# SwiGLU gate/up projection: two leading hidden blocks on the plain path instead of one, with slower pacing of the norm statistics and mixed operands

A Trainium2 kernel in Tile, reviewed for correctness before it was run.

## The reference

~~~python
import jax, jax.numpy as jnp
from jax import lax
import numpy as np
D_MODEL = 1024
BATCH = 1
SEQ = 1024
DEPTH = 2
N_MEM = 256
EPS = 1e-6
SC_WIDTH = D_MODEL // 2
SC_GROUPS = 8
CONV_K = 3
POOL_WIDTH = D_MODEL // 2
POOL_WINDOWS = (2, 4, 8, 16)
POOL_GROUP = POOL_WIDTH // len(POOL_WINDOWS)
EVEN_IN = 3 * SC_WIDTH + POOL_WIDTH
EVEN_MIX = SC_WIDTH + POOL_WIDTH
ML_HEADS = 4
ML_HEAD_DIM = 128
ML_WIDTH = ML_HEADS * ML_HEAD_DIM
ML_CHUNK = 64
MLA_HEADS = 8
QK_NOPE = 64
QK_ROPE = 32
V_DIM = 64
Q_LORA = 384
KV_LORA = 256
MLA_WIDTH = MLA_HEADS * V_DIM
Q_BLOCK = 128
ROPE_THETA = 10000.0
ODD_SIZES = (ML_WIDTH, ML_WIDTH, ML_WIDTH, ML_WIDTH, 2 * ML_HEADS, Q_LORA, KV_LORA, QK_ROPE)
ODD_SPLIT = tuple(int(v) for v in np.cumsum(ODD_SIZES)[:-1])
ODD_IN = sum(ODD_SIZES)
ODD_MIX = ML_WIDTH + MLA_WIDTH
XA_HEADS = 4
XA_HEAD_DIM = 128
XA_WIDTH = XA_HEADS * XA_HEAD_DIM
FFN_HIDDEN = ((8 * D_MODEL + 3 * 256 - 1) // (3 * 256)) * 256
N_EVEN = (DEPTH + 1) // 2
N_ODD = DEPTH // 2
kernel_name = 'hybrid_conv_pool_mlstm_mla_trunk'
def rmsnorm(x, g):
    xf = x.astype(jnp.float32)
    y = xf * lax.rsqrt(jnp.mean(xf * xf, axis=-1, keepdims=True) + EPS)
    return (y * g.astype(jnp.float32)).astype(x.dtype)
def causal_dwconv(u, w):
    c = u.shape[-1]
    return lax.conv_general_dilated(u, w[:, None, :].astype(u.dtype), window_strides=(1,),
                                    padding=[(CONV_K - 1, 0)],
                                    dimension_numbers=('NWC', 'WIO', 'NWC'),
                                    feature_group_count=c)
def causal_pool_mixer(u, pool_w, pool_scale):
    B, S, _ = u.shape
    ug = u.reshape(B, S, len(POOL_WINDOWS), POOL_GROUP)
    csum = jnp.cumsum(ug.astype(jnp.float32), axis=1)
    t1 = jnp.arange(1, S + 1)
    means = []
    for gi, w in enumerate(POOL_WINDOWS):
        cg = csum[:, :, gi]
        shifted = jnp.pad(cg, ((0, 0), (w, 0), (0, 0)))[:, :S]
        cnt = jnp.minimum(t1, w).astype(jnp.float32)
        means.append((cg - shifted) / cnt[None, :, None])
    pooled = jnp.stack(means, axis=2).astype(u.dtype)
    y = jnp.einsum('bsgc,gcd->bsgd', pooled - ug, pool_w)
    return y.reshape(B, S, POOL_WIDTH) * pool_scale
def even_mixer(h, w_in, conv_w, pool_w, pool_scale, w_out):
    z = h @ w_in
    g_b, g_c, xa, xb = jnp.split(z, [SC_WIDTH, 2 * SC_WIDTH, 3 * SC_WIDTH], axis=-1)
    ya = g_b * causal_dwconv(g_c * xa, conv_w)
    yb = causal_pool_mixer(xb, pool_w, pool_scale)
    return jnp.concatenate([ya, yb], axis=-1) @ w_out
def mlstm_chunkwise(q, k, v, i_pre, f_pre):
    B, S, H, D = q.shape
    L = ML_CHUNK
    NC = S // L
    def chunk(t):
        return t.reshape(B, NC, L, H, D).transpose(0, 3, 1, 2, 4)
    def chunk_g(t):
        return t.reshape(B, NC, L, H).transpose(0, 3, 1, 2)
    qc, kc, vc = chunk(q), chunk(k) * (D ** -0.5), chunk(v)
    ig = chunk_g(i_pre)
    bcum = jnp.cumsum(chunk_g(jax.nn.log_sigmoid(f_pre)), axis=-1)
    gtot = bcum[..., -1]
    a = gtot[..., None] - bcum + ig
    m_loc = jnp.max(a, axis=-1)
    w_loc = jnp.exp(a - m_loc[..., None])
    C_loc = jnp.einsum('bhcl,bhclv,bhclk->bhcvk', w_loc, vc, kc)
    n_loc = jnp.einsum('bhcl,bhclk->bhck', w_loc, kc)
    def step(carry, xs):
        C, n, m = carry
        g_c, m_l, C_l, n_l = xs
        m_new = jnp.maximum(g_c + m, m_l)
        s_old = jnp.exp(g_c + m - m_new)
        s_new = jnp.exp(m_l - m_new)
        C_new = s_old[..., None, None] * C + s_new[..., None, None] * C_l
        n_new = s_old[..., None] * n + s_new[..., None] * n_l
        return (C_new, n_new, m_new), (C, n, m)
    init = (jnp.zeros((B, H, D, D), jnp.float32), jnp.zeros((B, H, D), jnp.float32),
            jnp.zeros((B, H), jnp.float32))
    xs = (jnp.moveaxis(gtot, 2, 0), jnp.moveaxis(m_loc, 2, 0),
          jnp.moveaxis(C_loc, 2, 0), jnp.moveaxis(n_loc, 2, 0))
    _, (C_prev, n_prev, m_prev) = lax.scan(step, init, xs)
    C_prev = jnp.moveaxis(C_prev, 0, 2)
    n_prev = jnp.moveaxis(n_prev, 0, 2)
    m_prev = jnp.moveaxis(m_prev, 0, 2)
    causal = jnp.tril(jnp.ones((L, L), dtype=bool))
    dmat = jnp.where(causal, bcum[..., :, None] - bcum[..., None, :] + ig[..., None, :], -jnp.inf)
    inter = bcum + m_prev[..., None]
    m_t = jnp.maximum(inter, jnp.max(dmat, axis=-1))
    w_intra = jnp.exp(dmat - m_t[..., None])
    w_inter = jnp.exp(inter - m_t)
    sw = w_intra * jnp.einsum('bhcld,bhcsd->bhcls', qc, kc)
    num = (w_inter[..., None] * jnp.einsum('bhcvk,bhclk->bhclv', C_prev, qc)
           + jnp.einsum('bhcls,bhcsv->bhclv', sw, vc))
    den_raw = w_inter * jnp.einsum('bhck,bhclk->bhcl', n_prev, qc) + jnp.sum(sw, axis=-1)
    den = jnp.maximum(jnp.abs(den_raw), jnp.exp(-m_t))
    hc = num / den[..., None]
    return hc.transpose(0, 2, 3, 1, 4).reshape(B, S, H, D)
def rope_tables(positions):
    half = QK_ROPE // 2
    inv_freq = ROPE_THETA ** (-jnp.arange(half, dtype=jnp.float32) / half)
    ang = positions.astype(jnp.float32)[..., None] * inv_freq
    return jnp.cos(ang)[:, :, None, :], jnp.sin(ang)[:, :, None, :]
def apply_rope(t, cos, sin):
    half = t.shape[-1] // 2
    tf = t.astype(jnp.float32)
    t1, t2 = tf[..., :half], tf[..., half:]
    return jnp.concatenate([t1 * cos - t2 * sin, t1 * sin + t2 * cos], axis=-1).astype(t.dtype)
def mla_attention(q_nope, q_rope, k_nope, k_rope, v):
    B, S, H, _ = q_nope.shape
    nb = S // Q_BLOCK
    scale = (QK_NOPE + QK_ROPE) ** -0.5
    k_idx = jnp.arange(S)
    def to_blocks(t):
        return jnp.moveaxis(t.reshape(B, nb, Q_BLOCK, H, t.shape[-1]), 1, 0)
    def attend_block(args):
        blk, qn, qr = args
        s = (jnp.einsum('bqhd,bkhd->bhqk', qn, k_nope)
             + jnp.einsum('bqhr,bkr->bhqk', qr, k_rope)).astype(jnp.float32) * scale
        q_idx = blk * Q_BLOCK + jnp.arange(Q_BLOCK)
        s = jnp.where(k_idx[None, :] <= q_idx[:, None], s, -jnp.inf)
        p = jax.nn.softmax(s, axis=-1).astype(v.dtype)
        return jnp.einsum('bhqk,bkhd->bqhd', p, v)
    out = lax.map(attend_block, (jnp.arange(nb), to_blocks(q_nope), to_blocks(q_rope)))
    return jnp.moveaxis(out, 0, 1).reshape(B, S, H * V_DIM)
def odd_mixer(h, positions, w_in, gate_bias, ml_norm_g, q_norm_g, kv_norm_g, w_uq, w_ukv, w_out):
    B, S, _ = h.shape
    z = h @ w_in
    q_m, k_m, v_m, o_m, gates, c_q, c_kv, k_r = jnp.split(z, ODD_SPLIT, axis=-1)
    gates = (gates + gate_bias).astype(jnp.float32)
    i_pre, f_pre = gates[..., :ML_HEADS], gates[..., ML_HEADS:]
    hs = (B, S, ML_HEADS, ML_HEAD_DIM)
    hm = mlstm_chunkwise(q_m.reshape(hs).astype(jnp.float32), k_m.reshape(hs).astype(jnp.float32),
                         v_m.reshape(hs).astype(jnp.float32), i_pre, f_pre).astype(h.dtype)
    hm = jax.nn.sigmoid(o_m).reshape(hs) * hm
    hm = rmsnorm(hm, ml_norm_g.reshape(ML_HEADS, ML_HEAD_DIM)).reshape(B, S, ML_WIDTH)
    q = (rmsnorm(c_q, q_norm_g) @ w_uq).reshape(B, S, MLA_HEADS, QK_NOPE + QK_ROPE)
    kv = (rmsnorm(c_kv, kv_norm_g) @ w_ukv).reshape(B, S, MLA_HEADS, QK_NOPE + V_DIM)
    cos, sin = rope_tables(positions)
    q_nope, q_rope = q[..., :QK_NOPE], apply_rope(q[..., QK_NOPE:], cos, sin)
    k_nope, v = kv[..., :QK_NOPE], kv[..., QK_NOPE:]
    k_rope = apply_rope(k_r[:, :, None, :], cos, sin)[:, :, 0]
    ha = mla_attention(q_nope, q_rope, k_nope, k_rope, v)
    return jnp.concatenate([hm, ha], axis=-1) @ w_out
def memory_cross_attention(h, mem_n, wq, wkv, wo):
    B, S, _ = h.shape
    q = (h @ wq).reshape(B, S, XA_HEADS, XA_HEAD_DIM)
    k, v = jnp.split(mem_n @ wkv, 2, axis=-1)
    k = k.reshape(B, N_MEM, XA_HEADS, XA_HEAD_DIM)
    v = v.reshape(B, N_MEM, XA_HEADS, XA_HEAD_DIM)
    s = jnp.einsum('bshd,bmhd->bhsm', q, k).astype(jnp.float32) * (XA_HEAD_DIM ** -0.5)
    p = jax.nn.softmax(s, axis=-1).astype(v.dtype)
    return jnp.einsum('bhsm,bmhd->bshd', p, v).reshape(B, S, XA_WIDTH) @ wo
def swiglu(h, w_gate_up, w_down):
    g, u = jnp.split(h @ w_gate_up, 2, axis=-1)
    return (jax.nn.silu(g) * u) @ w_down
def setup_inputs(seed: int = 0) -> dict:
    key = jax.random.key(seed)
    ks = iter(jax.random.split(key, 40))
    f32 = jnp.float32
    def dense(shape, fan_in):
        return jax.random.normal(next(ks), shape, f32) * (fan_in ** -0.5)
    def gain(shape):
        return 1.0 + 0.05 * jax.random.normal(next(ks), shape, f32)
    x = jax.random.normal(next(ks), (BATCH, SEQ, D_MODEL), f32)
    mem = jax.random.normal(next(ks), (BATCH, N_MEM, D_MODEL), f32)
    offsets = jax.random.randint(next(ks), (BATCH, 1), 0, 1024, dtype=jnp.int32)
    positions = offsets + jnp.arange(SEQ, dtype=jnp.int32)[None, :]
    f_bias = jnp.linspace(3.0, 6.0, ML_HEADS, dtype=f32)[None, :] + 0.1 * jax.random.normal(next(ks), (N_ODD, ML_HEADS), f32)
    i_bias = 0.1 * jax.random.normal(next(ks), (N_ODD, ML_HEADS), f32)
    return {
        'x': x,
        'mem': mem,
        'positions': positions,
        'norm_mix_g': gain((DEPTH, D_MODEL)),
        'norm_xattn_g': gain((DEPTH, D_MODEL)),
        'mem_norm_g': gain((DEPTH, D_MODEL)),
        'xattn_wq': dense((DEPTH, D_MODEL, XA_WIDTH), D_MODEL),
        'xattn_wkv': dense((DEPTH, D_MODEL, 2 * XA_WIDTH), D_MODEL),
        'xattn_wo': dense((DEPTH, XA_WIDTH, D_MODEL), XA_WIDTH),
        'norm_ffn_g': gain((DEPTH, D_MODEL)),
        'ffn_w_gate_up': dense((DEPTH, D_MODEL, 2 * FFN_HIDDEN), D_MODEL),
        'ffn_w_down': dense((DEPTH, FFN_HIDDEN, D_MODEL), FFN_HIDDEN),
        'ev_w_in': dense((N_EVEN, D_MODEL, EVEN_IN), D_MODEL),
        'ev_conv_w': dense((N_EVEN, CONV_K, SC_WIDTH), CONV_K),
        'ev_pool_w': dense((N_EVEN, len(POOL_WINDOWS), POOL_GROUP, POOL_GROUP), POOL_GROUP),
        'ev_pool_scale': 1.0 + 0.1 * jax.random.normal(next(ks), (N_EVEN, POOL_WIDTH), f32),
        'ev_w_out': dense((N_EVEN, EVEN_MIX, D_MODEL), EVEN_MIX),
        'od_w_in': dense((N_ODD, D_MODEL, ODD_IN), D_MODEL),
        'od_gate_bias': jnp.concatenate([i_bias, f_bias], axis=-1),
        'od_ml_norm_g': gain((N_ODD, ML_WIDTH)),
        'od_q_norm_g': gain((N_ODD, Q_LORA)),
        'od_kv_norm_g': gain((N_ODD, KV_LORA)),
        'od_w_uq': dense((N_ODD, Q_LORA, MLA_HEADS * (QK_NOPE + QK_ROPE)), Q_LORA),
        'od_w_ukv': dense((N_ODD, KV_LORA, MLA_HEADS * (QK_NOPE + V_DIM)), KV_LORA),
        'od_w_out': dense((N_ODD, ODD_MIX, D_MODEL), ODD_MIX),
        'final_norm_g': gain((D_MODEL,)),
    }
def reference(x, mem, positions, norm_mix_g, norm_xattn_g, mem_norm_g, xattn_wq, xattn_wkv, xattn_wo,
              norm_ffn_g, ffn_w_gate_up, ffn_w_down, ev_w_in, ev_conv_w, ev_pool_w, ev_pool_scale,
              ev_w_out, od_w_in, od_gate_bias, od_ml_norm_g, od_q_norm_g, od_kv_norm_g, od_w_uq,
              od_w_ukv, od_w_out, final_norm_g):
    for layer in range(DEPTH):
        h = rmsnorm(x, norm_mix_g[layer])
        if layer % 2 == 0:
            e = layer // 2
            mix = even_mixer(h, ev_w_in[e], ev_conv_w[e], ev_pool_w[e], ev_pool_scale[e], ev_w_out[e])
        else:
            o = layer // 2
            mix = odd_mixer(h, positions, od_w_in[o], od_gate_bias[o], od_ml_norm_g[o], od_q_norm_g[o],
                            od_kv_norm_g[o], od_w_uq[o], od_w_ukv[o], od_w_out[o])
        x = x + mix
        mem_n = rmsnorm(mem, mem_norm_g[layer])
        x = x + memory_cross_attention(rmsnorm(x, norm_xattn_g[layer]), mem_n,
                                       xattn_wq[layer], xattn_wkv[layer], xattn_wo[layer])
        x = x + swiglu(rmsnorm(x, norm_ffn_g[layer]), ffn_w_gate_up[layer], ffn_w_down[layer])
    return rmsnorm(x, final_norm_g)
_drawn_inputs = setup_inputs
def setup_inputs(seed=0):
    import zlib
    import numpy as np
    out = dict(_drawn_inputs(seed))
    spreads = {}
    factors = {'norm_xattn_g': 8.0,
     'mem_norm_g': 5.96,
     'od_q_norm_g': 8.0,
     'od_kv_norm_g': 8.0,
     'od_ml_norm_g': 3.325}
    for name, (base, spread) in spreads.items():
        noise = np.random.default_rng([zlib.crc32(name.encode()), seed]).standard_normal(out[name].shape)
        drawn = base * np.exp(spread * noise) if base else spread * noise
        out[name] = __import__('jax').numpy.asarray(drawn.astype(out[name].dtype))
    for name, factor in factors.items():
        out[name] = (out[name] * factor).astype(out[name].dtype)
    return out
~~~

## The kernel before

This version passed the check below.

Parts that the change does not touch are left out, as marked.

~~~python
from collections import deque
from contextlib import ExitStack
import numpy as np
import concourse.bass as bass
import concourse.tile as tile
from concourse import mybir
from concourse.masks import make_identity
F32 = mybir.dt.float32
F32R = mybir.dt.float32r
BF16 = mybir.dt.bfloat16
I32 = mybir.dt.int32
AF = mybir.ActivationFunctionType
ALU = mybir.AluOpType
AX = mybir.AxisListType
PSUM = bass.MemoryType.PSUM
P = 128
T = 1024
D = 1024
KB = D // P
HT = 512
NH = T // HT
NMEM = 256
FFN = 2816
FB = FFN // P
EPS = 1e-6
NEG = -1e30
SCRATCH = 4096
# ... lines 28 to 30 left out
class Threads:
# ... lines 32 to 51 left out
    def run(self):
        while self.live:
            best, soon = None, None
            for t in self.live:
# ... lines 56 to 58 left out
                if at <= self.now:
                    if best is None or t[:2] < best[:2]:
                        best = t
                elif soon is None or at < soon:
                    soon = at
            if best is None:
# ... lines 65 to 87 left out
class Down:
    FORM = (("11", "11", "a", 0, 0, 1), ("12", "21", "b", 0, 0, 1), ("s2", "t2", "a", 0, 1, 1), ("s1", "t1", "c", 1, 1, -1),
            ("s3", "t3", "a", 1, 1, -1), ("s4", "22", "c", 0, 1, 1), ("22", "t4", "a", 1, 0, -1))
    def __init__(self, t, tags, eng=None, sign=1, pace=None):
        self.t, self.tags, self.eng, self.sign, self.pace = t, list(tags), eng or t.nc.vector, sign, pace
# ... lines 93 to 105 left out
    def feed(self, c, i, h, tile):
        if c not in self.ev:
            self.ev[c] = {nm: Event() for nm in ("11", "21", "22", "t1", "t2", "t3", "t4")}
            self.over[c] = Event()
            self.t.th.spawn(self.build(c))
        self.full[c, i, h] = tile
    def build(self, c):
# ... lines 113 to 130 left out
        t.nc.vector.tensor_sub(b11, b11, b12)
        yield from operand("t1", b11)
        b22 = yield from tile(1, 1)
        t.nc.vector.scalar_tensor_tensor(b11, b11, -1.0, b22, op0=ALU.mult, op1=ALU.subtract)
        yield from operand("t2", b11)
        b21 = yield from tile(1, 0)
        yield from operand("21", b21, False)
        t.nc.vector.tensor_sub(b12, b22, b12)
        yield from operand("t3", b12)
        yield from operand("22", b22, False)
        t.nc.vector.scalar_tensor_tensor(b11, b11, -1.0, b21, op0=ALU.mult, op1=ALU.subtract)
        yield from operand("t4", b11)
    def out(self, c):
        t, nc, banks = self.t, self.t.nc, {}
        for w, r, to, i, h, sign in self.FORM:
# ... lines 146 to 150 left out
            for m in range(4):
                new = (to, m) not in banks
                if new:
                    banks[to, m] = t.ps("dn")
                ps = banks[to, m]
                t.mm3(ps, [(hi[:, m, :], lo[:, m, :])], [(rh, rl)], first=new, onto=not new)
                x = t.xT[h][4 * i + m]
                getattr(nc.vector, op)(x, x, ps)
# ... lines 159 to 170 left out
class Trunk:
    D1, D2, D3 = 15000, 6000, 20000
    PARTS = ((0, slice(0, HT)), (1, slice(0, 256)), (1, slice(256, HT)))
    BUFS = {"xg": 32, "g": 20, "o": 8, "p": 7, "pt": 4, "r": 4, "rb": 2}
    RAWS = 5
    def __init__(self, tc, ctx, ins):
        self.tc, self.nc, self.ins = tc, tc.nc, ins
        pool = lambda name, bufs, **kw: ctx.enter_context(tc.tile_pool(name=name, bufs=bufs, **kw))
# ... lines 179 to 188 left out
    def g(self, tag="g", shape=(P, HT), dt=F32, name="g"):
        return self.gp.tile(list(shape), dt, tag=tag, name=name, bufs=self.BUFS[tag])
    def ps(self, name="ps"):
        return self.pp.tile([P, HT], F32, tag="ps", name=name)
    def col(self, n=4, name="c"):
        return self.sp.tile([P, n], F32, tag="c", name=name)
# ... lines 195 to 201 left out
    def tr(self, out, src, k=P):
        self.th.now += 109.0
        self.nc.tensor.transpose(out, src, self.ident[:k, :k])
    def mm3(self, out, lhs, rhs, first=True, last=True, onto=False):
        n = len(lhs)
        for i, ((lh, ll), (rh, rl)) in enumerate(zip(lhs, rhs)):
            self.mm(out, lh, rh, first and i == 0, False, onto)
            self.mm(out, lh, rl, False, False, onto)
            self.mm(out, ll, rh, False, last and i == n - 1, onto)
    def split(self, src, hi, lo, scale=None):
        nc = self.nc
# ... lines 213 to 242 left out
    def fetch(self):
        while self.loads and len(self.raws) + self.held < self.depth:
            src, a, c, fill, more = self.loads.popleft()
            raw = self.wp.tile([P, a, c], F32, tag="wraw", name="wraw", bufs=self.RAWS)
# ... lines 247 to 254 left out
    def split_w(self, raw, eng=None):
        hi = self.wp.tile(list(raw.shape), F32R, tag="whi", name="whi")
        lo = self.wp.tile(list(raw.shape), F32R, tag="wlo", name="wlo")
# ... lines 258 to 260 left out
    def prefetch(self, n=None):
        n = self.ahead if n is None else n
        self.fetch()
        while len(self.ready) < n and self.todo:
            if self.todo[0] is not None:
                if self.pair is None:
                    self.pair = self.pair_blocks(*self.todo[0])
                if next(self.pair, True):
                    self.pair = None
                    self.todo.popleft()
            elif self.raws:
                self.todo.popleft()
                self.split_w(self.raws.popleft()[0])
# ... lines 274 to 276 left out
    def pair_blocks(self, order, eng):
        names, raw, step = deque(("s1", "11", "12", "s3", "22")), {}, {}
        reads = {"s1": 2, "11": 3, "12": 2, "s3": 1, "22": 1}
        def get(nm):
            while nm not in raw:
# ... lines 282 to 290 left out
        def add(nm, place, other):
# ... lines 292 to 295 left out
            emit = step[nm].emit
            step[nm].emit = lambda: (emit(), read({"s2": "11"}.get(other, other)))
        for nm in order:
            tile = get(nm)
            if step.get(nm):
                step[nm].flush()
            self.split_w(tile, eng)
            read({"s2": "11", "s4": "12"}.get(nm, nm))
            if nm == "11":
                add("s2", "11", "s1")
            elif nm == "12":
                add("s4", "12", "s2")
            yield False
    def block(self):
        self.prefetch(1)
        b = self.ready.popleft()
        if self.lend is not None and len(self.raws) <= 2 and len(self.ready) <= 1:
# ... lines 313 to 316 left out
            for tag in self.extra:
                self.spare.setdefault(tag, []).append(self.wp.tile([P, HT], F32R, tag="wraw", name="lent", bufs=self.RAWS))
# ... lines 319 to 331 left out
    def take(self, tag, **kw):
# ... lines 333 to 335 left out
        t = self.gp.tile([P, HT], kw.get("dt", F32), tag=tag, name=kw["name"], bufs=self.BUFS[tag]) if own == tag else \
            self.wp.tile([P, HT], kw.get("dt", F32), tag=own, name=kw["name"])
# ... lines 338 to 392 left out
    def norm_stats(self, N, h, acc, rows=True, delay=None):
# ... lines 394 to 396 left out
        N.col[h] = self.cp.tile([P, 4], F32, tag=f"col{h}", name="ncol", bufs=2)
# ... lines 398 to 407 left out
    def setup(self, N, evacs):
        nc, ins, cp = self.nc, self.ins, self.cp
        self.ident = cp.tile([P, P], F32, tag="ident", name="ident")
        make_identity(nc, self.ident)
        self.ones = cp.tile([P, 1], F32, tag="ones", name="ones")
# ... lines 413 to 415 left out
        self.xT = [[self.xp.tile([P, HT], F32, tag=f"x{h}_{k}", name=f"x{h}_{k}") for k in range(KB)] for h in range(NH)]
# ... lines 417 to 434 left out
        t0 = cp.tile([P, 16], F32, tag="gains0", name="gains0")
        t1 = cp.tile([P, 82], F32, tag="gains1", name="gains1")
        self.gains["mix"] = (t0, 0)
        for name, key in (("xa", "norm_xattn_g"), ("mem", "mem_norm_g"), ("ffn", "norm_ffn_g"), ("final", "final_norm_g"),
# ... lines 439 to 444 left out
            nc.gpsimd.dma_start(out=rows[n:n + m, :], in_=vec.rearrange("(m p) -> m p", p=P))
            self.gains[name] = (t1, n)
            n += m
        ps = self.ps("gps")
        self.tr(ps[:, :16], rows0, 16)
        ready = nc.vector.tensor_copy(t0, ps[:, :16])
        self.consts = cp.tile([P, 2], F32, tag="consts", name="consts")
        nc.gpsimd.dma_start(out=self.consts, in_=ins["consts"])
        self.recip = cp.tile([P, 16], F32, tag="recip", name="recip")
# ... lines 454 to 456 left out
        def turn(h, k):
# ... lines 458 to 460 left out
            hi, lo = self.g("xg", dt=F32R, name="xgh"), self.g("xg", dt=F32R, name="xgl")
            first.append(nc.scalar.activation(hi, ps, AF.Identity, scale=self.gain("mix", k)))
            nc.vector.scalar_tensor_tensor(lo, ps, self.gain("mix", k), hi.bitcast(F32), op0=ALU.mult, op1=ALU.subtract)
            N.xg[h].append((hi, lo))
# ... lines 465 to 468 left out
        def square(h, k):
# ... lines 470 to 472 left out
            else:
                sq = self.g("p", name="sq")
                nc.scalar.activation(sq, self.xT[h][k], AF.Square)
                nc.gpsimd.tensor_add(accs[h], accs[h], sq)
        accs, wb, first = [None, None], [], []
        steps = [(h, k) for h in range(NH) for k in range(KB)]
        for s in steps[:3]:
            turn(*s)
        with self.tc.issue_after(ready.ins), self.tc.issue_after(first[0].ins):
            for _ in range(2):
                wb.append(self.block())
# ... lines 484 to 505 left out
        self.tr(ps[:, :P], rows)
        nc.vector.tensor_copy(t1, ps[:, :82])
        self.neg = cp.tile([P, 2 * KB], F32, tag="neg", name="neg")
        nc.vector.tensor_scalar(self.neg, self.gain("ffn", 0, 2 * KB), -1.0, None, op0=ALU.mult)
# ... lines 510 to 533 left out
    def outproj(self, acts, evs=None, on_half=None, on_quarter=None, part=range(4), on_block=None, sub=False):
# ... lines 535 to 543 left out
        if on_half is None and on_quarter is None:
            for q in part:
                u = self.block()
                for h in range(NH):
# ... lines 548 to 552 left out
                    if h == 0:
                        self.prefetch()
        elif on_half is None:
            for i in range(2):
                u = self.unit()
# ... lines 558 to 715 left out
    LATENT = (("q", 0), ("kv", 0), ("kv", 1), ("q", 1), ("q", 2))
# ... lines 717 to 772 left out
    def gate_columns(self, gt):
        nc, ins = self.nc, self.ins
        ct = lambda name, shape=(P, 4, 8): self.cp.tile(list(shape), F32, tag="ml_" + name, name="ml_" + name)
# ... lines 776 to 778 left out
        self.cap = self.cp.tile([P, P], F32, tag="mask", name="cap")
# ... lines 780 to 829 left out
    def token_proj(self, N, evac):
        banks = [self.ps("tp") for _ in range(4)]
        for u in range(2):
            ws = self.ks(*self.unit())
            for cp in range(4):
                for i in range(2):
                    c = 2 * cp + i
                    h, o = c // 4, (c % 4) * P
                    xs = [(a[:, o:o + P], b[:, o:o + P]) for a, b in N.xg[h][4 * u:4 * u + 4]]
                    self.mm3(banks[cp][:, i * 256:(i + 1) * 256], xs, ws, first=u == 0 and i == 0, last=u == 1 and i == 1)
                    if not i:
                        yield 0
# ... lines 842 to 846 left out
    def mlstm_half(self, hd, h, L):
# ... lines 848 to 871 left out
        S = self.ps("S")
# ... lines 873 to 876 left out
        C = L["C"].get(hd)
        Cs = []
        for c in range(4):
# ... lines 880 to 883 left out
            self.mm(kv[:, 0:129], kw[:, sl[c]], v[2 * h + c // 2][:, c % 2, e, :])
            new = self.cring[:, self.cn % 5, :]
            self.cn += 1
            if C is None:
                nc.vector.tensor_copy(new, kv[:, 0:129])
            else:
                nc.vector.scalar_tensor_tensor(new, C, ex[:, 3, cols[c]:cols[c] + 1], kv[:, 0:129], op0=ALU.mult, op1=ALU.add)
            C = new
        th.give("pt", 1)
# ... lines 893 to 950 left out
    def rope_compact(self):
# ... lines 952 to 978 left out
        self.trig = self.cp.tile([P, 2, P], F32, tag="trig", name="trig")
# ... lines 980 to 1024 left out
    def both_heads(self, src, name, eng):
        first = self.split_g(src, None, "xg", name)
        second = tuple(self.g("xg", (96, HT), F32R, name + part) for part in "hl")
        for a, b in zip(first, second):
            eng.dma_start(out=b[0:64].bitcast(F32), in_=a[64:128].bitcast(F32))
        return first, second
    def odd_mixer(self, N, on_half, mem):
        nc, ins, th = self.nc, self.ins, self.th
        ev = lambda *n: [ev(*n[1:]) for _ in range(n[0])] if n else Event()
        L = {"qk_ev": ev(4, 2), "gc_ev": Event(), "v_ev": ev(2), "s_ev": ev(2), "C_ev": ev(4), "hm_ev": ev(2, 2), "hm": [[None, None] for _ in range(NH)], "C": {},
# ... lines 1035 to 1038 left out
        self.cring, self.cn = self.cp.tile([P, 5, 129], F32, tag="cring", name="cring"), 0
# ... lines 1040 to 1137 left out
        scales = self.cp.tile([P, 2, NH, 4], F32, tag="scales", name="scales")
# ... lines 1139 to 1171 left out
        both = self.cp.tile([P, 2, P], BF16, tag="mask", name="mask")
# ... lines 1173 to 1183 left out
        kr = self.cp.tile([P, HT], F32R, tag="cring", name="kr")
# ... lines 1185 to 1281 left out
        ORDER = [(pr, qq, e) for pr in range(4) for qq in (2, 3, 0, 1) for e in range(2)]
        rsums = self.cp.tile([P, 32, 2, 2], F32, tag="ml_ex", name="rsums")
        def soften(n, b, banks, mx, res):
            yield 2200
            pr, qq, e = ORDER[n]
            hd, h, sums = 2 * pr + e, qq // 2, rsums[:, n]
            col = slice((2 * qq + b) % 4, (2 * qq + b) % 4 + 1)
# ... lines 1289 to 1305 left out
        def score_stream():
            for n, (pr, qq, e) in enumerate(ORDER):
                    h, hd = qq // 2, 2 * pr + e
                    yield [k_ev[pr], qs_ev[0], qs_ev[1], q_ev[hd][h]]
# ... lines 1310 to 1312 left out
                    for b in range(2):
# ... lines 1314 to 1318 left out
                        for j in range(h + 1):
# ... lines 1320 to 1322 left out
                            diag = j == h
                            self.mm3(ps[:, 0:w], [(qh_[0:96, o:o + P], ql_[0:96, o:o + P])], [(kh, kl)], last=not diag)
                            if diag:
                                self.mm(ps[:, w - P:w], identb, mask, False, True)
# ... lines 1327 to 1338 left out
        def value_stream():
            prev = deque()
            def finish(prev):
# ... lines 1342 to 1374 left out
                if qq == 1 and hd % 4 == 3:
                    th.give("xg", 8)
            for n, (pr, qq, e) in enumerate(ORDER):
                hd = 2 * pr + e
                if (qq, e) == (2, 0):
# ... lines 1380 to 1476 left out
    def mem_load(self, mem):
        nc = self.nc
        toks = {}
        parts, s2 = self.col(4, "mp"), self.col(2, "ms")
        for b in range(2):
            for q in range(2):
# ... lines 1483 to 1486 left out
        def scale():
# ... lines 1488 to 1492 left out
            v = parts.rearrange("p (b q) -> p b q", q=2)
            nc.vector.tensor_add(s2, v[:, :, 0], v[:, :, 1])
            r = self.rsqrt_cols(s2, 2, 1.0 / D, "mr")
            for b in range(2):
                for q in range(2):
# ... lines 1498 to 1517 left out
    def mem_side(self, mem):
# ... lines 1519 to 1531 left out
        for k in range(KB):
            ws = self.ks(self.block())
            for b in range(2):
                self.mm3(vps[b], [(mT[k][0][:, b * P:(b + 1) * P], mT[k][1][:, b * P:(b + 1) * P])], ws, first=k == 0, last=k == KB - 1)
            self.prefetch()
            yield 0
# ... lines 1538 to 1546 left out
    def cross_attention(self, N, layer, mem, on_quarter):
        nc, th = self.nc, self.th
        q, q_ev = {}, {(h, i): Event() for h in range(NH) for i in range(4)}
        o, o_ev = [[None, None] for _ in range(NH)], [Event() for _ in range(NH)]
        down = Down(self, ["r"] * self.BUFS["r"] + ["o"] * 4)
        def q_evac(i):
            def run(h, ps):
                q[h, i] = self.split_g(ps, None, "o" if i < 2 else "g", "q")
                th.set(q_ev[h, i], 1800)
                return
                yield
            return run
        def attend(hp, h):
            yield [q_ev[h, 2 * hp], q_ev[h, 2 * hp + 1], N.col_ev[h], mem.ev]
            rs, nrs = self.col(4, "rs"), self.col(4, "nrs")
            nc.vector.tensor_scalar(rs, N.col[h], P ** -0.5, None, op0=ALU.mult)
            nc.vector.tensor_scalar(nrs, N.col[h], -(P ** -0.5), None, op0=ALU.mult)
            p_tag, t_tag = ("xg", "xg") if hp else (("p", "g")[h], "pt")
            probs, soft = [None] * 4, [Event() for _ in range(4)]
            def soften(b, sc, mx):
                yield 800
                sm, ri = self.col(2, "sm"), self.col(2, "ri")
                p = self.g(p_tag, (P, 2, NMEM), name="p")
                for e in range(2):
                    nc.scalar.activation(p[:, e, :], sc[:, e * NMEM:(e + 1) * NMEM], AF.Exp, bias=mx[:, e:e + 1], scale=rs[:, b:b + 1],
                                         accum_out=sm[:, e:e + 1])
                yield 800
                nc.vector.reciprocal(ri, sm)
                nc.vector.tensor_scalar(p[:, 0, :], p[:, 0, :], ri[:, 0:1], None, op0=ALU.mult)
                nc.gpsimd.tensor_scalar(p[:, 1, :], p[:, 1, :], ri[:, 1:2], None, op0=ALU.mult)
                probs[b] = p
                th.set(soft[b], 800)
            for b in range(4):
                sc = self.ps("sc")
                for e in range(2):
                    qh, ql = q[h, 2 * hp + e]
                    self.mm3(sc[:, e * NMEM:(e + 1) * NMEM], [(qh[:, b * P:(b + 1) * P], ql[:, b * P:(b + 1) * P])], [mem.kT[2 * hp + e]])
                mx = self.col(2, "mx")
                nc.vector.tensor_reduce(mx, sc.rearrange("p (e m) -> p e m", e=2), AX.X, ALU.max)
                nc.vector.tensor_scalar(mx, mx, nrs[:, b:b + 1], None, op0=ALU.mult)
                th.spawn(soften(b, sc, mx))
                yield 0
            yield soft
            def turn(e, mb):
                tp = self.ps("pt")
                for b in range(4):
                    self.tr(tp[:, b * P:(b + 1) * P], probs[b][:, e, mb * P:(mb + 1) * P])
                return self.split_g(tp, None, t_tag, "pT")
            acc, prev = [None, None], None
            for e, mb in ((0, 0), (0, 1), (1, 0), (1, 1), (2, 0)):
                cur = (e, mb, turn(e, mb)) if e < 2 else None
                ev = Event()
                th.set(ev, 1700)
                if prev is not None:
                    pe, pmb, pt, pev = prev
                    yield pev
                    if pmb == 0:
                        acc[pe] = self.ps("o")
                    vh, vl = mem.v[pmb]
                    c0 = (2 * hp + pe) * P
                    self.mm3(acc[pe], [(vh[:, c0:c0 + P], vl[:, c0:c0 + P])], [pt], first=pmb == 0, last=pmb == 1)
                    if pmb == 1:
                        if hp:
                            o[h][pe] = self.split_g(acc[pe], None, "g", "oT")
                        else:
                            ot = self.g("o", name="oT")
                            nc.scalar.copy(ot, acc[pe])
                            down.feed(0, pe, h, ot)
                if cur is not None:
                    prev = (*cur, ev)
                    yield 0
            if hp:
                th.set(o_ev[h], 1800)
        for hp in range(2):
            for h in range(NH):
                th.spawn(attend(hp, h), rank=1)
        yield from self.proj_pairs(N, [q_evac(i) for i in range(4)])
        yield from down.out(0)
        yield from self.outproj(o, o_ev, None, on_quarter)
    def plan_ffn(self, layer):
        wgu, wd = self.ins["ffn_w_gate_up"][layer], self.ins["ffn_w_down"][layer]
        for j in range(FB):
            if j == 0:
                for r in (0, HT):
                    for c in (0, FFN):
                        self.plan(wgu[r:r + HT, c:c + P].rearrange("(k p) c -> p k c", p=P), 4, P)
            else:
                self.plan_pair(wgu, j * P, FFN + j * P, [w for w, _ in self.order(j)])
            if j % 2 == 0 and j:
                self.plan_down(wd, (j - 2) * P)
        self.plan_rows(wd, (FB - 2) * P)
    ORDER = {"mid": (("11", "11"), ("12", "21"), ("s2", "t2"), ("s1", "t1"), ("s3", "t3"), ("s4", "22"), ("22", "t4")),
             "first": (("11", "11"), ("12", "21"), ("s1", "t1"), ("s4", "22"), ("s2", "t2"), ("s3", "t3"), ("22", "t4")),
             "last": (("11", "11"), ("12", "21"), ("s2", "t2"), ("s1", "t1"), ("s3", "t3"), ("22", "t4"), ("s4", "22"))}
    BANK = {"11": "a", "12": "b", "s2": "a", "s1": "c", "s3": "a", "s4": "c", "22": "a"}
    @classmethod
    def order(cls, j):
        return cls.ORDER["last" if j == FB - 1 else "first" if j == 1 else "mid"]
    def norm_quarter(self, N, gname, off):
        nc, th = self.nc, self.th
        B = N.b = {}
        N.b_ev = {nm: Event() for nm in ("11", "21", "12", "22", "t1", "t2", "t3", "t4")}
        N.free12 = Event()
        x, g = self.xT, [self.gain(gname, off + k) for k in range(KB)]
        ng = [self.neg[:, off + k:off + k + 1] for k in range(KB)]
        accs, t, b12 = [None] * 2, [None] * 4, [None] * 4
        def plain(nm, i, h):
            B[nm] = []
            tag = "g" if nm == "12" else "xg"
            for k in range(4 * i, 4 * i + 4):
                hi, lo = self.g(tag, dt=F32R, name="xgh"), self.g(tag, dt=F32R, name="xgl")
                self.split(x[h][k], hi, lo, g[k])
                B[nm].append((hi, lo))
            th.set(N.b_ev[nm], 2000)
        def mixed(nm, tag, srcs, make):
            B[nm] = []
            for k in range(4):
                make(k)
                hi, lo = self.g(tag, dt=F32R, name="xth"), self.g(tag, dt=F32R, name="xtl")
                self.split(srcs[k], hi, lo)
                B[nm].append((hi, lo))
                yield 1500
            th.set(N.b_ev[nm], 500)
        def stats():
            for h in range(NH):
                for k in range(KB):
                    sq = self.g("p", name="sq")
                    nc.scalar.activation(sq, x[h][k], AF.Square)
                    if k == 0:
                        accs[h] = sq
                    else:
                        nc.vector.tensor_add(accs[h], accs[h], sq)
                    yield 750
            ps = self.ps("ssq")
            yield 1500
            self.col_sums(ps[:, 0:4], accs[0], stop=False)
            self.col_sums(ps[:, 4:8], accs[1], start=False)
            cols = self.g("p", (P, 3, 8), name="ncols")
            v, y, tmp = (cols[:, n, :] for n in range(3))
            nc.vector.tensor_scalar(v, ps[:, 0:8], 1.0 / D, EPS, op0=ALU.mult, op1=ALU.add)
            self.rsqrt(v, y, tmp)
            for h in range(NH):
                N.col[h] = y[:, 4 * h:4 * h + 4]
            yield 5500
            for h in range(NH):
                psb = self.bcast_cols(N.col[h], "rbp")
                N.rb[h] = self.g("rb", name="rb")
                nc.scalar.copy(N.rb[h], psb)
                th.set(N.rb_ev[h], 0)
        def t1(k):
            b12[k], t[k] = self.g("g", name="b12"), self.g("pt", name="bt")
            nc.scalar.activation(b12[k], x[1][k], AF.Identity, scale=g[k])
            nc.vector.scalar_tensor_tensor(t[k], x[0][k], g[k], b12[k], op0=ALU.mult, op1=ALU.subtract)
        def t2(k):
            nc.vector.scalar_tensor_tensor(t[k], x[1][4 + k], ng[4 + k], t[k], op0=ALU.mult, op1=ALU.subtract)
        def t3(k):
            nc.vector.scalar_tensor_tensor(b12[k], x[1][4 + k], g[4 + k], b12[k], op0=ALU.mult, op1=ALU.subtract)
        def t4(k):
            nc.vector.scalar_tensor_tensor(t[k], x[0][4 + k], ng[4 + k], t[k], op0=ALU.mult, op1=ALU.subtract)
        def run(i, h):
            plain(f"{i + 1}{h + 1}", i, h)
            if (i, h) == (1, 1):
                th.spawn(rest())
        def rest():
            yield 1000
            yield from stats_first()
            yield from mixed("t1", "o", t, t1)
            yield from mixed("t2", "xg", t, t2)
            yield from mixed("t3", "g", b12, t3)
            yield N.free12
            yield from mixed("t4", "g", t, t4)
        def stats_first():
            th.spawn(stats())
            yield 12000
        return run
    def ffn(self, N, layer, on_half, on_block=None):
        nc, th = self.nc, self.th
        last = FB // 2 - 1
        hid, hid_ev = [[None, None], [None, None]], [Event(), Event()]
        down = Down(self, ["pt"] * 4 + ["g"] * 4 + ["r"] * self.BUFS["r"], nc.vector, -1, 2400)
        def hidden(j, h, t):
            if j // 2 < last:
                down.feed(j // 2, j % 2, h, t)
                return
            yield (down, 2)
            hid[h][j % 2] = down.parts(t, nc.vector)[:2]
            if j % 2:
                th.set(hid_ev[h], 1500)
        def gate_up(j):
            start, last = j == 1, j == FB - 1
            bank, t, done = {}, {}, {}
            def new(nm, ps):
                t[nm] = self.g("p", name="f")
                nc.scalar.copy(t[nm], ps)
            def gate(h, g):
                yield N.rb_ev[h]
                nc.vector.tensor_mul(g, g, N.rb[h])
                yield 2800
                nc.scalar.activation(g, g, AF.Silu)
                yield 900
                nc.vector.tensor_mul(g, g, N.rb[h])
                done[h] = g
            def up(h, u, out=None):
                while h not in done:
                    yield 500
                out = done[h] if out is None else out
                nc.vector.tensor_mul(out, u, done[h])
                yield from hidden(j, h, out)
            def after(w, ps):
                if w == "11":
                    new("p", ps)
                elif w == "12":
                    nc.vector.tensor_add(t["p"], t["p"], ps)
                    th.spawn(gate(0, t["p"]))
                elif w == "s2" and start:
                    nc.vector.tensor_add(t["u"], t["u"], ps)
                    th.spawn(gate(1, t["u"]))
                elif w == "s2":
                    new("u", ps)
                elif w == "s1":
                    new("v", ps)
                elif w == "s3":
                    nc.vector.tensor_add(t["v"], t["v"], ps)
                    if start:
                        th.spawn(up(1, t["v"], t["v"]))
                    if last:
                        new("w", ps)
                elif w == "s4" and start:
                    new("u", ps)
                elif w == "s4":
                    nc.vector.tensor_add(t["u"], t["u"], ps)
                    th.spawn(gate(1, t["u"]))
                    th.spawn(up(1, t["v"], t["v"]))
                elif last:
                    nc.vector.tensor_add(t["w"], t["w"], ps)
                    th.spawn(up(0, t["w"]))
                else:
                    th.spawn(up(0, ps))
            for w, b in self.order(j):
                wt = self.block()
                self.prefetch()
                yield N.b_ev[b]
                to = "d" if last and w == "22" else self.BANK[w]
                first = to not in bank
                if first:
                    bank[to] = self.ps("gu")
                self.mm3(bank[to], self.ks(wt), N.b[b], first=first, onto=not first)
                after(w, bank[to])
                yield 0
        def gate_up_plain():
            ws = [[], []]
            def evac(h, gp, up):
                yield N.rb_ev[h]
                t = self.g("p", name="f")
                nc.vector.tensor_mul(t, gp, N.rb[h])
                yield 1500
                nc.scalar.activation(t, t, AF.Silu)
                yield 1200
                nc.vector.scalar_tensor_tensor(t, t, -1.0, up, op0=ALU.mult, op1=ALU.mult)
                nc.vector.tensor_mul(t, t, N.rb[h])
                yield from hidden(0, h, t)
            for h, first, second in ((0, "11", "21"), (1, "12", "22")):
                ps = [self.ps("gu"), self.ps("gu")]
                for i, b in enumerate((first, second)):
                    yield N.b_ev[b]
                    for n in range(2):
                        if h == 0:
                            ws[i].append(self.block())
                        self.mm3(ps[n], self.ks(ws[i][n]), N.b[b], i == 0, i == 1)
                        if h == 0 and i == 0:
                            self.prefetch()
                        yield 0
                    if b == "12":
                        th.set(N.free12, 0)
                        self.prefetch()
                th.spawn(evac(h, *ps))
        def down_last():
            return self.outproj(hid, hid_ev, on_half, on_block=on_block, sub=True)
        for j in range(FB):
            yield from gate_up(j) if j else gate_up_plain()
            if j == 1:
                yield N.rb_ev
            if j % 2 == 0 and j:
                yield from down.out(j // 2 - 1)
        yield from down_last()
    def final_norm(self, out):
        nc, th = self.nc, self.th
        accs, gain = [[] for _ in self.PARTS], []
        last = len(self.PARTS) - 1
        def on_block(p, k):
            h, ts = self.PARTS[p]
            if not gain:
                for q in range(2):
                    gain.append(self.g("xg", name="fg"))
                    nc.gpsimd.dma_start(out=gain[q], in_=self.ins["final_norm_g"][q * HT:(q + 1) * HT].partition_broadcast(P))
            sq = self.g("xg", name="sq")[:, 0:ts.stop - ts.start]
            nc.scalar.activation(sq, self.xT[h][k][:, ts], AF.Square)
            if k % 4 == 0:
                accs[p].append(sq)
            else:
                (nc.gpsimd if k < 4 else nc.vector).tensor_add(accs[p][-1], accs[p][-1], sq)
            if k == KB - 1:
                th.spawn(rows(p, h, ts), rank=1)
        def rows(p, h, ts):
            nb = (ts.stop - ts.start) // P
            yield (2500, 1500, 0)[p]
            sums = self.ps("ssq")
            self.col_sums(sums, accs[p], nb=nb)
            r = self.rsqrt_cols(sums[:, 0:nb], nb, 1.0 / D, "n")
            if p < last:
                yield 2000
            for b in range(nb):
                t0 = ts.start + b * P
                for q in range(2):
                    ps = self.ps("fps")
                    for j in range(4):
                        self.tr(ps[:, j * P:(j + 1) * P], self.xT[h][4 * q + j][:, t0:t0 + P])
                    o = self.g("g", name="fo")
                    if p < last and q:
                        nc.scalar.activation(o, ps, AF.Identity, scale=r[:, b:b + 1])
                        nc.gpsimd.tensor_mul(o, o, gain[q])
                    else:
                        nc.vector.scalar_tensor_tensor(o, ps, r[:, b:b + 1], gain[q], op0=ALU.mult, op1=ALU.mult)
                    eng = nc.scalar if p == last and not q else nc.sync
                    eng.dma_start(out=out[0][h * HT + t0:h * HT + t0 + P, q * HT:(q + 1) * HT], in_=o)
                yield 0
        return on_block
class Mem:
    def __init__(self, layer, tag, tok_tag):
        self.layer, self.tag, self.tok_tag = layer, tag, tok_tag
        self.kT, self.v, self.mT, self.ev, self.turned = [], [], [], Event(), Event()
def trunk(tc, ins, out, parts=("mix0", "xa0", "ffn0", "mix1", "xa1", "ffn1")):
    with ExitStack() as ctx:
        t = Trunk(tc, ctx, ins)
        def main():
            N = [Norm() for _ in range(6)]
            mem = [Mem(0, "g", "o"), Mem(1, "g", "g")]
            names = [("mix", 0), ("xa", 0), ("ffn", 0), ("mix", KB), ("xa", KB), ("ffn", KB)]
            def after(i):
                if names[i][0] == "ffn":
                    return t.norm_quarter(N[i], *names[i])
                return lambda h: t.norm_half(N[i], h, *names[i], names[i][0] != "xa")
            for plan in (t.plan_even, lambda: t.plan_cross(0), lambda: t.plan_ffn(0), t.plan_odd, lambda: t.plan_cross(1), lambda: t.plan_ffn(1)):
                plan()
            yield from t.even_mixer(N[0], after(1), mem[0])
            yield from t.cross_attention(N[1], 0, mem[0], after(2))
            yield from t.ffn(N[2], 0, after(3))
            yield from t.odd_mixer(N[3], after(4), mem[1])
            yield from t.cross_attention(N[4], 1, mem[1], after(5))
            yield from t.ffn(N[5], 1, lambda h: None, t.final_norm(out))
        t.th.spawn(main(), rank=10)
        t.th.run()
def _consts():
    f = (10000.0 ** (-np.arange(16) / 16)).astype(np.float32)
    p = np.arange(P)
    return np.stack([f[p % 16], np.where(p % 32 < 16, -1.0, 1.0).astype(np.float32)], axis=1).astype(np.float32)
_INS = ["x", "mem", "positions", "norm_mix_g", "norm_xattn_g", "mem_norm_g", "xattn_wq", "xattn_wkv", "xattn_wo",
        "norm_ffn_g", "ffn_w_gate_up", "ffn_w_down", "ev_w_in", "ev_conv_w", "ev_pool_w", "ev_pool_scale", "ev_w_out",
        "od_w_in", "od_gate_bias", "od_ml_norm_g", "od_q_norm_g", "od_kv_norm_g", "od_w_uq", "od_w_ukv", "od_w_out",
        "final_norm_g"]
def kernel(**inputs):
# ... lines 1908 to 1913 left out
    for name, a in data.items():
        arrays[f"in_{name}_dram"] = a
        aps[name] = nc.dram_tensor(f"in_{name}_dram", a.shape, mybir.dt.from_np(a.dtype), kind="ExternalInput").ap()
    out = nc.dram_tensor("out_0_dram", (1, T, D), F32, kind="ExternalOutput").ap()
# ... lines 1918 to 1922 left out
~~~

## The change

The first hidden blocks of each FFN run while the norm statistics and the mixed operands t1 to t4 are still being built. The change computes blocks 0 and 1 as ordinary four-quarter products, so the seven-product scheme starts at block 2, when its operands should be ready. The special "first" order goes away. The statistics and mixed operands are emitted at a gentler pace to relieve the vector and scalar engines.

~~~diff
--- before.py
+++ after.py
@@ -1625,24 +1625,24 @@
         yield from self.outproj(o, o_ev, None, on_quarter)
     def plan_ffn(self, layer):
         wgu, wd = self.ins["ffn_w_gate_up"][layer], self.ins["ffn_w_down"][layer]
         for j in range(FB):
-            if j == 0:
+            if j < self.PLAIN:
                 for r in (0, HT):
-                    for c in (0, FFN):
+                    for c in (j * P, FFN + j * P):
                         self.plan(wgu[r:r + HT, c:c + P].rearrange("(k p) c -> p k c", p=P), 4, P)
             else:
                 self.plan_pair(wgu, j * P, FFN + j * P, [w for w, _ in self.order(j)])
             if j % 2 == 0 and j:
                 self.plan_down(wd, (j - 2) * P)
         self.plan_rows(wd, (FB - 2) * P)
+    PLAIN = 2
     ORDER = {"mid": (("11", "11"), ("12", "21"), ("s2", "t2"), ("s1", "t1"), ("s3", "t3"), ("s4", "22"), ("22", "t4")),
-             "first": (("11", "11"), ("12", "21"), ("s1", "t1"), ("s4", "22"), ("s2", "t2"), ("s3", "t3"), ("22", "t4")),
              "last": (("11", "11"), ("12", "21"), ("s2", "t2"), ("s1", "t1"), ("s3", "t3"), ("22", "t4"), ("s4", "22"))}
     BANK = {"11": "a", "12": "b", "s2": "a", "s1": "c", "s3": "a", "s4": "c", "22": "a"}
     @classmethod
     def order(cls, j):
-        return cls.ORDER["last" if j == FB - 1 else "first" if j == 1 else "mid"]
+        return cls.ORDER["last" if j == FB - 1 else "mid"]
     def norm_quarter(self, N, gname, off):
         nc, th = self.nc, self.th
         B = N.b = {}
         N.b_ev = {nm: Event() for nm in ("11", "21", "12", "22", "t1", "t2", "t3", "t4")}
@@ -1664,9 +1664,9 @@
                 make(k)
                 hi, lo = self.g(tag, dt=F32R, name="xth"), self.g(tag, dt=F32R, name="xtl")
                 self.split(srcs[k], hi, lo)
                 B[nm].append((hi, lo))
-                yield 1500
+                yield 1900
             th.set(N.b_ev[nm], 500)
         def stats():
             for h in range(NH):
                 for k in range(KB):
@@ -1675,9 +1675,9 @@
                     if k == 0:
                         accs[h] = sq
                     else:
                         nc.vector.tensor_add(accs[h], accs[h], sq)
-                    yield 750
+                    yield 900
             ps = self.ps("ssq")
             yield 1500
             self.col_sums(ps[:, 0:4], accs[0], stop=False)
             self.col_sums(ps[:, 4:8], accs[1], start=False)
@@ -1716,9 +1716,9 @@
             yield N.free12
             yield from mixed("t4", "g", t, t4)
         def stats_first():
             th.spawn(stats())
-            yield 12000
+            yield 14500
         return run
     def ffn(self, N, layer, on_half, on_block=None):
         nc, th = self.nc, self.th
         last = FB // 2 - 1
@@ -1732,9 +1732,9 @@
             hid[h][j % 2] = down.parts(t, nc.vector)[:2]
             if j % 2:
                 th.set(hid_ev[h], 1500)
         def gate_up(j):
-            start, last = j == 1, j == FB - 1
+            last = j == FB - 1
             bank, t, done = {}, {}, {}
             def new(nm, ps):
                 t[nm] = self.g("p", name="f")
                 nc.scalar.copy(t[nm], ps)
@@ -1757,23 +1757,16 @@
                     new("p", ps)
                 elif w == "12":
                     nc.vector.tensor_add(t["p"], t["p"], ps)
                     th.spawn(gate(0, t["p"]))
-                elif w == "s2" and start:
-                    nc.vector.tensor_add(t["u"], t["u"], ps)
-                    th.spawn(gate(1, t["u"]))
                 elif w == "s2":
                     new("u", ps)
                 elif w == "s1":
                     new("v", ps)
                 elif w == "s3":
                     nc.vector.tensor_add(t["v"], t["v"], ps)
-                    if start:
-                        th.spawn(up(1, t["v"], t["v"]))
                     if last:
                         new("w", ps)
-                elif w == "s4" and start:
-                    new("u", ps)
                 elif w == "s4":
                     nc.vector.tensor_add(t["u"], t["u"], ps)
                     th.spawn(gate(1, t["u"]))
                     th.spawn(up(1, t["v"], t["v"]))
@@ -1792,9 +1785,9 @@
                     bank[to] = self.ps("gu")
                 self.mm3(bank[to], self.ks(wt), N.b[b], first=first, onto=not first)
                 after(w, bank[to])
                 yield 0
-        def gate_up_plain():
+        def gate_up_plain(j):
             ws = [[], []]
             def evac(h, gp, up):
                 yield N.rb_ev[h]
                 t = self.g("p", name="f")
@@ -1803,9 +1796,9 @@
                 nc.scalar.activation(t, t, AF.Silu)
                 yield 1200
                 nc.vector.scalar_tensor_tensor(t, t, -1.0, up, op0=ALU.mult, op1=ALU.mult)
                 nc.vector.tensor_mul(t, t, N.rb[h])
-                yield from hidden(0, h, t)
+                yield from hidden(j, h, t)
             for h, first, second in ((0, "11", "21"), (1, "12", "22")):
                 ps = [self.ps("gu"), self.ps("gu")]
                 for i, b in enumerate((first, second)):
                     yield N.b_ev[b]
@@ -1816,15 +1809,16 @@
                         if h == 0 and i == 0:
                             self.prefetch()
                         yield 0
                     if b == "12":
-                        th.set(N.free12, 0)
+                        if j == self.PLAIN - 1:
+                            th.set(N.free12, 0)
                         self.prefetch()
                 th.spawn(evac(h, *ps))
         def down_last():
             return self.outproj(hid, hid_ev, on_half, on_block=on_block, sub=True)
         for j in range(FB):
-            yield from gate_up(j) if j else gate_up_plain()
+            yield from (gate_up if j >= self.PLAIN else gate_up_plain)(j)
             if j == 1:
                 yield N.rb_ev
             if j % 2 == 0 and j:
                 yield from down.out(j // 2 - 1)
~~~

## The check

The check is the build for the chip, then a run in the instruction-level simulator with its race detector on. The run must end, and the outputs must be finite and agree with the reference within bounds. The ways it can end:

A. it passes
B. a data race: two accesses to the same memory (SBUF, PSUM or DRAM) that nothing orders, a PSUM bank conflict among them
C. a semaphore race: a wait that different increments can meet, or an increment or clear that is not ordered with a wait and can change what the wait sees
D. deadlock or hang: instructions wait on each other for ever, whether the build finds the cycle, the simulator stops, or the run times out
E. NaN or inf turns up in an output or on the way
F. wrong values: finite, but they differ from the reference by more than the check allows
G. a read of memory that was never written or still holds another tile's data, or an access out of bounds
H. the build refuses the kernel: no space, an operand or instruction that the hardware rules do not allow, or a check of the builder such as low-precision accumulation
I. the chip stops the program with an error

## The review, before the run

**Plan against consumption.** For `j < self.PLAIN`, `plan_ffn` queues gate and up for rows 0:512, then gate and up for rows 512:1024. `gate_up_plain` fills `ws[0][0], ws[0][1], ws[1][0], ws[1][1]` in that order. The columns `j * P` and `FFN + j * P` are right. `plan_down` still follows block 2, matching `down.out(0)`. Safe.

**Sign and destination.** The plain path yields `-silu(g)*u` through the `-1.0` in `scalar_tensor_tensor`. `Down(..., -1, 2400)` and `sub=True` undo the sign. Block 0 already used this path, and `hidden(j, h, t)` now feeds `(0, 1, h)`. The inner `j` is a parameter, so the closures are sound. Safe.

**Removed order.** Every use of `start` and of `ORDER["first"]` is gone, and `order` is only called for j >= 2. Safe.

**`B["12"]` and `free12`.** Eight "g" tiles for `12`, four for `b12` and eight for t3 fill the 20 slots. t4 reuses the slots of `12`. The event is now set only after block 1's last "12" product, so t4 is not emitted before those reads. Safe.

**"p" slots (7).** After block 1, `Down` holds four tiles and block 2 adds p, u and v. That makes seven, the same as the steady state. Safe.

**Weights.** Four blocks are live per plain j. The prefetch after "12" reuses slots whose reads are already emitted. This is the old j=0 pattern repeated.

**Down operands.** t2 of `Down` may take "g" slots close to t4's last "g" tiles, while earlier operands may wait for "pt" slots that t4 releases. If t2's "g" tiles came before t4's last pair, a cycle is possible. It depends on the tag order in lines not shown.

**PSUM banks (least trusted).** The PSUM page gives eight 2 KiB banks per partition, and every `self.ps` tile is one full bank.
- Each plain block opens four: `ps = [self.ps("gu"), self.ps("gu")]` for each of two halves.
- Their only reader is `evac`, which begins `yield N.rb_ev[h]` and multiplies by `N.rb[h]`.
- `N.rb` comes from `stats()`, which itself needs a bank for `ssq` and then one for each `rbp`.

Before the change, blocks 0 and 1 held 4 + 3 banks (a, b, c), so one was always left for `ssq` and then `rbp`. The guard `if j == 1: yield N.rb_ev` stopped anything further. That was safe at any pace. Now blocks 0 and 1 hold 4 + 4 = 8, and the guard is reached only after all eight have been written.

Safety therefore rests on `ssq` and both `rbp` being emitted before the eighth `gu` bank. Tiles of one tag take slots in code order. If the statistics come later, `ssq` or `rbp` waits for a `gu` bank, that bank waits for `evac`, and `evac` waits for `N.rb`.

The timing works out as follows.
- One block is 12 matmuls of 512 columns, about 2.6 µs at the warm rate. The seventh bank is first written after 12 blocks, about 31 µs into the FFN.
- If thread delays accumulate exactly, `ssq` comes 1 + 16×0.9 + 1.5 ≈ 17 µs after the last quarter and `rbp` about 22 µs after it. That fits.
- If a delay counts from the moment the thread resumes, a step of `stats()` runs only when main yields, once per 2.6 µs block. Only about 12 of its 16 steps are out when the seventh bank is written. `ssq` then follows all eight banks, and the build finds the cycle.

`best[:2]` and `self.now` suggest delays counted from `now`, but those lines are left out. Main also has rank 10 and never waits for a mixed operand during the plain blocks, so it gives the statistics no extra time.

**Numerics and races.** Plain products remove additions, and Tile orders the accesses. There is no new dtype or shape.

A 0.42, B 0.01, C 0.01, D 0.50, E 0.01, F 0.02, G 0.01, H 0.02, I 0.00

Forecast: D

## The result

The version deadlocked.

~~~text
DeadlockException: Deadlock detected!
Tile mask_12930 (needed by I-12931, InstTensorCopy from kernel.py::1174) is waiting for a slot of tag 'mask' (without tag= or offset=, a tile's tag is its name) of pool 'const' (bufs=1); all of that tag's slots are held by cap_10069.
Tile ssq_4519 (needed by I-4526, InstMatmult from kernel.py::201) is waiting for a slot of tag 'ps' of pool 'ps' (bufs=8); all of that tag's slots are held by gu_4164, gu_4165, gu_4238, gu_4239, gu_4328, gu_4329, gu_4428, gu_4429.
Tile whi_4653 (needed by I-4655, InstTensorCopy from kernel.py::258) is waiting for a slot of tag 'whi' (without tag= or offset=, a tile's tag is its name) of pool 'w' (bufs=4); all of that tag's slots are held by whi_4470, whi_4474, whi_4584, whi_4614.
Tile wraw_4657 (needed by I-4658, InstDMACopy from kernel.py::248) is waiting for a slot of tag 'wraw' (without tag= or offset=, a tile's tag is its name) of pool 'w' (bufs=5); all of that tag's slots are held by wraw_4280, wraw_4346, wraw_4374, wraw_4588, wraw_4618.
If the tiles on a line above must be live at the same time, raise bufs= for their tag or give some of them another tag.
  line 1912, in kernel: with tile.TileContext(nc) as tc:
~~~

## Why

**The eight holders.** The tool line says `ssq_4519` waits for a slot of tag `ps` (`bufs=8`), and all eight are held by `gu` tiles. Their numbers come in neighbouring pairs: 4164/4165, 4238/4239, 4328/4329 and 4428/4429. Only `ps = [self.ps("gu"), self.ps("gu")]` in `gate_up_plain` makes `gu` tiles in pairs. That line runs twice per call, once for each `h`. With `PLAIN = 2` the function is called for blocks 0 and 1, which gives 2 × 2 pairs, or eight tiles. The numbers lie well below `cap_10069` and `mask_12930` of the odd mixer, so this is the FFN of layer 0.

**Order in the code.** The numbers place all eight `gu` tiles before `ssq_4519`. The evacuations come after the statistics. `evac` starts with `yield N.rb_ev[h]`, and that event is set in `stats()` only after `ssq` has been used, `rbp` made and `N.rb[h]` copied.

**The cycle.**
- The holders are the earlier `gu` tiles, and the waiter is the later `ssq`.
- A `gu` slot comes free only after its readers: `nc.vector.tensor_mul(t, gp, N.rb[h])` and the following read of `up`.
- Both need `N.rb`, whose data come from `ssq`. So `ssq` waits for `gu`, `gu` for `evac`, `evac` for `N.rb`, and `N.rb` for `ssq`.

The events order only how the Python code emits instructions. The code therefore ran on to the odd mixer, and the cycle appeared when slots were assigned.

**Why the old version was safe.** Block 1 then ran through `gate_up`. Banks b and c were read there by `nc.scalar.copy(t[nm], ps)` or `tensor_add`, which need no `N.rb`. Only bank a ended in `up(0, ps)`. So 4 + 1 banks depended on `N.rb`, and at most 4 + 3 were open before `if j == 1:` / `yield N.rb_ev`. That guard is unchanged, but now it is reached only after eight dependent banks have been written.

**The other lines of the message.** `whi_4653`, `wraw_4657` and `mask_12930` all come after `ssq_4519`. They fit work stuck behind the missing bank, but the left-out lines do not let each be traced. No `g`, `p` or `pt` slot is named.

**Repair.** None is shown. The smallest one (not run) waits before the last plain pair opens:

~~~python
for h, first, second in ((0, "11", "21"), (1, "12", "22")):
    if j == self.PLAIN - 1 and h == 1:
        yield N.rb_ev
    ps = [self.ps("gu"), self.ps("gu")]
~~~

At most six `gu` banks are then open when `ssq` and the two `rbp` tiles are emitted. At least two banks remain whatever the pace, so by the count this removes the cycle and does not merely move it. `stats()` is spawned from `rest()` after a fixed delay and waits for no event, so the new wait closes no loop with it. It may cost time on the tensor engine. Setting `PLAIN = 1` would lower the bank count too, but without the "first" order it is a different program from the one that passed (not run).

**Other changed lines.** The weight plan, the `j` argument, the removed order, the moved `free12`, `yield 1900` and `yield 14500` are not in the cycle. `yield 900` in `stats()` stands ahead of `ssq`. No run shows whether `yield 750` would have put `ssq` before the last pair. Even then the build would depend on pacing, not on a wait.

**Not settled.** Why `ssq` fell behind all eight banks is open, because the body of `Threads` that accounts for delays is largely left out.

## On a chip

The build stops, so no program reaches a chip. The objection is real all the same: the Trainium skill's page "PSUM — Partial Sum Buffer" gives eight banks per partition, and by the code all eight hold data whose readers need a result that must first pass through a ninth, so this order could not run to its end.

## The review in hindsight

The review chose D and named the cycle in the tool's message. The deciding step was the count "Now blocks 0 and 1 hold 4 + 4 = 8", together with the remark that the guard is reached only after all eight have been written.

One step was right in its conclusion but coarser than it could be: "Before the change, blocks 0 and 1 held 4 + 3 banks (a, b, c), so one was always left". Banks b and c were emptied by `scalar.copy` and `tensor_add` without `N.rb`, and only a waited through `up(0, ps)`. The old margin was wider, and the contrast with the new code sharper, than stated.

The timing work left both orders of `ssq` open, and the tile numbers decide for the late one. They do not confirm the figure "about 12 of its 16 steps", nor that delays count from resumption. The suspicion about `Down`'s t2 and the `g` slots has no support in the message, which names no `g` slot. The dismissals of weights and `p` slots are not contradicted, since the `whi` and `wraw` lines come later in code order.

## What to carry to other kernels

When a change swaps a path that drains its PSUM banks at once for one that drains them only after a later result, count the banks held until that result, and add those the result itself needs. Compare the sum with the pool's `bufs` at the guard that is meant to bound it, and check that the guard still stands before the last bank is opened. If only pacing numbers put the producer first in code order, replace them by an explicit wait.
